# A change to a kernel

A Trainium2 kernel in Tile. Each change is traced through the code before it is run; then its result is given, and at the end why.

## The inputs

From the reference program:

~~~python
D_MODEL = 1024
BATCH = 1
SEQ = 256
DEPTH = 1
CHUNK = 64
CONV_DIM = D_MODEL
CONV_WIDTH = 31
GLA_HEADS = 4
GLA_DK = D_MODEL // 2
GLA_DV = D_MODEL
GLA_HK = GLA_DK // GLA_HEADS
GLA_HV = GLA_DV // GLA_HEADS
GATE_RANK = 16
GATE_TAU = 16.0
N_GROUPS = 8
EXPERTS_PER_GROUP = 8
N_EXPERTS = N_GROUPS * EXPERTS_PER_GROUP
TOP_K = 2
D_EXPERT = D_MODEL // 2
MOE_BLOCK = 128
LN_EPS = 1e-5
RMS_EPS = 1e-6
DEEPNORM_ALPHA = (2.0 * DEPTH) ** 0.25
DEEPNORM_BETA = (8.0 * DEPTH) ** -0.25
IN_SPLITS = (CONV_DIM, CONV_DIM, GLA_DK, GLA_DK, GLA_DV, GLA_DV, GATE_RANK, D_MODEL, D_MODEL)
D_IN_PROJ = sum(IN_SPLITS)
PLE_DIM = 256
EPS = 1e-6
LRU_WIDTH = 1024
LRU_BLOCKS = 8
LRU_BLOCK = LRU_WIDTH // LRU_BLOCKS
LRU_CONV = 4
LRU_C = 8.0
N_HEADS = 8
HEAD_DIM = 128
N_KV_HEADS = 2
GROUP = N_HEADS // N_KV_HEADS
ATTN_WIDTH = N_HEADS * HEAD_DIM
KV_WIDTH = N_KV_HEADS * HEAD_DIM
IDX_HEADS = 8
IDX_DIM = 64
TOPK_MAX = 256
Q_BLOCK = 128
N_BUCKETS = 32
MAX_DISTANCE = 128
D_FF = 3072
def setup_inputs(seed=0):
    out = dict(first_inputs(seed))
    for name, value in second_inputs(seed + 1).items():
        if name != "x":
            out[name + "_2"] = value
    return out
def setup_inputs(seed=0):
    import zlib
    import numpy as np
    out = dict(_drawn_inputs(seed))
    spreads = {}
    factors = {'b_in': 3.885,
     'conv_b': 3.681,
     'conv_ln_g': 2.86,
     'conv_ln_b': 5.34,
     'b_conv_out': 4.132,
     'b_gate_up': 3.554,
     'gla_norm_g': 3.708,
     'b_router_group': 6.873,
     'b_router_expert': 7.423,
     'lru_conv_b_2': 4.165,
     'lru_ba_2': 64.0,
     'lru_bx_2': 43.147,
     'q_norm_2': 8.0,
     'k_norm_2': 8.0,
     'ffn_conv_b_2': 8.0,
     'ple_norm_2': 7.568}
    for name, (base, spread) in spreads.items():
        noise = np.random.default_rng([zlib.crc32(name.encode()), seed]).standard_normal(out[name].shape)
        drawn = base * np.exp(spread * noise) if base else spread * noise
        out[name] = __import__('jax').numpy.asarray(drawn.astype(out[name].dtype))
    for name, factor in factors.items():
        out[name] = (out[name] * factor).astype(out[name].dtype)
    return out
~~~

## The kernel

This version passes the check below. Parts that the changes do not touch are left out, as marked.

~~~python
import math
from contextlib import ExitStack
import numpy as np
import concourse.bass as bass
import concourse.tile as tile
from concourse import mybir
F32 = mybir.dt.float32
F32R = mybir.dt.float32r
I32 = mybir.dt.int32
U32 = mybir.dt.uint32
AF = mybir.ActivationFunctionType
ALU = mybir.AluOpType
AX = mybir.AxisListType
PSUM = bass.MemoryType.PSUM
T = 256
D = 1024
P = 128
KC = D // P
NT = T // P
ALPHA = 2.0 ** 0.25
LN_EPS = 1e-5
RMS_EPS = 1e-6
CW = 31
N_EXP = 64
CAP = 32
N_BLK = 15
N_RING = (4, 9, 4)
def _wT(w):
    n = w.shape[1]
    return np.ascontiguousarray(w.reshape(8, P, n // 256, 256).transpose(2, 1, 0, 3)).reshape(-1, P, 2048)
def _wK(w):
    k, n = w.shape
    return np.ascontiguousarray(w.reshape(k // 512, 4, P, n // 512, 512).transpose(3, 0, 2, 1, 4)).reshape(-1, P, 2048)
def _pcol(v):
    v = np.asarray(v)
    lead = int(np.prod(v.shape[:-1])) if v.ndim > 1 else 1
    a = v.reshape(lead, -1, P)
    return a.transpose(2, 1, 0).reshape(P, -1)
VEC = {}
ROW = {}
CON = {}
def _pack(spec, parts):
    off = 0
    for name, n in parts:
        spec[name] = (off, n)
        off += n
    return off
NVEC = _pack(VEC, [
# ... lines 49 to 53 left out
NROW = _pack(ROW, [
    ("b_k", 512), ("b_v", 1024), ("b_out", 1024),
    ("ln1_g", 1024), ("ln1_b", 1024), ("ln2_g", 1024), ("ln2_b", 1024),
    ("mix_norm", 1024), ("ffn_norm", 1024), ("ple_norm", 1024),
])
NCON = _pack(CON, [("ident", 128), ("sl", 128), ("su", 128), ("cind", 2), ("iota", 64), ("causal", 128), ("buck", 384)])
# ... lines 60 to 66 left out
    def put(name, a):
        o, n = CON[name]
        c[:, o:o + n] = a
# ... lines 70 to 83 left out
def layout(inp):
# ... lines 85 to 90 left out
    def col(n):
        return w_in[:, OFF1[n][0]:OFF1[n][1]]
    def b1(n):
        return g["b_in"][0][OFF1[n][0]:OFF1[n][1]]
# ... lines 95 to 113 left out
    w2 = g["w_in_2"][0]
    lx, lg, qq, kk, vv, qi, ki, wi, ga, gb = np.split(w2, np.cumsum([1024, 1024, 1024, 256, 256, 512, 64, 8, 1024])[:9], axis=1)
    ga, lb = _wT(ga), _wT(g["w_lru_br_2"][0])
    parts = [_wT(lx), _wK(np.concatenate([kk, vv], 1)), _wT(qq), _wT(qi), _wT(lg),
             ga[0:2], lb[0:2], ga[2:4], lb[2:4], _wT(gb), _wT(g["w_attn_br_2"][0]), _wK(g["w_out_2"][0])]
    up = _wT(g["w_up_2"][0])
    for i in range(12):
# ... lines 121 to 141 left out
    out["vec"] = np.ascontiguousarray(np.concatenate([_pcol(vec[n]) for n in VEC], 1))
    row = {
        "b_k": b1("k"), "b_v": b1("v"), "b_out": g["b_out"][0],
        "ln1_g": g["ln1_g"][0], "ln1_b": g["ln1_b"][0],
        "ln2_g": g["ln2_g"][0], "ln2_b": g["ln2_b"][0],
        "mix_norm": g["mix_norm_2"][0], "ffn_norm": g["ffn_norm_2"][0], "ple_norm": g["ple_norm_2"][0],
    }
    out["row"] = np.ascontiguousarray(np.concatenate([row[n] for n in ROW])[None, :])
    out["con"] = consts()
    return out
class Builder:
    def __init__(self, tc, I, ctx, probe=None):
        self.tc, self.nc, self.I = tc, tc.nc, I
# ... lines 155 to 158 left out
        pool = lambda **k: ctx.enter_context(tc.tile_pool(**k))
        self.cpool = pool(name="cpool", bufs=1)
        self.ring = pool(name="ring", bufs=N_RING[0])
        self.small = pool(name="small", bufs=2)
        self.psum = pool(name="psum", bufs=8, space=PSUM)
        self.vec = self.cpool.tile([P, NVEC], F32, tag="vec", name="vec")
        self.con = self.cpool.tile([P, NCON], F32, tag="con", name="con")
        self.ones = self.cpool.tile([P, P], F32, tag="ones", name="ones")
        self.mhalf = self.cpool.tile([P, 8], F32, tag="mhalf", name="mhalf")
        self.x1 = self.cpool.tile([P, NT, D], F32, tag="x1", name="x1")
        self.acc = self.cpool.tile([P, NT, D], F32, tag="acc", name="acc")
        self.gain = self.cpool.tile([P, D], F32, tag="gain", name="gain")
        self.rb = self.cpool.tile([P, 8, T], F32, tag="rb", name="rb")
    def nm(self, s):
        self.n += 1
        return f"{s}_{self.n}"
    def t(self, pool, shape, tag, dt=F32, bufs=None):
        kw = {} if bufs is None else {"bufs": bufs}
        return pool.tile(shape, dt, tag=tag, name=self.nm(tag), **kw)
    def ps(self):
        return self.t(self.psum, [P, 512], "ps")
    def v(self, name, i=0, n=1):
        o, _ = VEC[name]
        return self.vec[:, o + i:o + i + n]
    def c(self, name):
        o, n = CON[name]
        return self.con[:, o:o + n]
    def row(self, pool, name, tag=None, n=None, bufs=None):
        o, w = ROW[name]
        t = self.t(pool, [P, w], tag or name, bufs=bufs)
        self.nc.sync.dma_start(t, self.I["row"][0:1, o:o + w].to_broadcast([P, w]))
        return t
    def spread_row(self, pool, name):
        nc = self.nc
        o, w = ROW[name]
        t = self.t(pool, [P, w], name)
        nc.scalar.dma_start(t[0:1, :], self.I["row"][0:1, o:o + w])
        for c in range(0, w, 512):
            ps = self.ps()
            nc.tensor.matmul(ps, self.ones[0:1, :], t[0:1, c:c + 512], start=True, stop=True)
            nc.scalar.copy(t[:, c:c + 512], ps)
        return t
    def load_gain(self, name):
        o, w = ROW[name]
        self.nc.sync.dma_start(self.gain, self.I["row"][0:1, o:o + w].to_broadcast([P, w]))
    def load(self, src, pool=None):
        w = self.t(pool or self.ring, [P, 2048], "w")
        self.nc.sync.dma_start(w, src)
        return w
    def next_w(self):
        self.wi += 1
        return self.load(self.W[self.wi - 1])
    def pump(self, n=None):
        if n is None:
            while self.fg or self.bg:
                (self.fg or self.bg).pop(0)()
            return
        if self.fg:
            self.fg.pop(0)()
        for _ in range(min(n, len(self.bg))):
            self.bg.pop(0)()
    def split(self, src, shape, pool, tag="hl"):
        nc = self.nc
        hi = self.t(pool, shape, tag + "h", F32R, bufs=3)
        lo = self.t(pool, shape, tag + "l", F32R, bufs=2)
        nc.scalar.copy(hi, src)
        nc.vector.tensor_tensor(lo, src, hi.bitcast(F32), ALU.subtract)
        self.pump(self.npump)
        return hi, lo
    def split_psum(self, hi, lo, ps):
        self.nc.scalar.copy(hi, ps)
        self.nc.vector.tensor_tensor(lo, ps, hi.bitcast(F32), ALU.subtract)
# ... lines 231 to 266 left out
    def rpow(self, out, src, scale, eps):
        n = out.shape[-1]
        t = self.t(self.small, [P, n], "rp")
        self.nc.vector.tensor_scalar(t, src, scale, eps, ALU.mult, ALU.add)
        self.nc.gpsimd.tensor_tensor(out, t, self.mhalf[:, :n], ALU.pow)
    def ln_stats(self, st, t, c, y):
        self.nc.vector.bn_stats(st[:, t, c, :], y)
    def layer_norm(self, st, t, y, out, g, b):
        nc = self.nc
        mv = self.t(self.small, [P, 2], "bmv")
        nc.vector.bn_aggr(mv, st[:, t].rearrange("p a b -> p (a b)"))
        rs = self.t(self.small, [P, 1], "brs")
        self.rpow(rs, mv[:, 1:2], 1.0, LN_EPS)
        for c in range(2):
            cs = slice(c * 512, (c + 1) * 512)
            nc.vector.scalar_tensor_tensor(out[:, cs], y[:, cs], mv[:, 0:1], g[:, cs], ALU.subtract, ALU.mult)
        for c in range(2):
            cs = slice(c * 512, (c + 1) * 512)
            nc.vector.scalar_tensor_tensor(out[:, cs], out[:, cs], rs, b[:, cs], ALU.mult, ALU.add)
    def setup(self):
        nc, I = self.nc, self.I
        cp = self.cpool
        self.wsm = self.t(cp, [P, KC, 88], "wsm")
        self.rel = self.t(cp, [32, 8], "rel")
        nc.scalar.dma_start(self.wsm, I["wsm"].rearrange("p (k c) -> p k c", k=KC))
        nc.scalar.dma_start(self.vec, I["vec"])
        nc.scalar.dma_start(self.con, I["con"])
        nc.scalar.dma_start(self.rel, I["rel"])
        nc.vector.memset(self.ones, 1.0)
        nc.vector.memset(self.mhalf, -0.5)
    def block1(self):
        nc, I, tc = self.nc, self.I, self.tc
        self.W, self.wi = I["w1"], 0
        ident = self.c("ident")
        with ExitStack() as es:
            self.hl = es.enter_context(tc.tile_pool(name="hl1", bufs=3, side="right"))
            late = es.enter_context(tc.tile_pool(name="late", bufs=2, side="right"))
            front = es.enter_context(ExitStack())
            s = front.enter_context(tc.tile_pool(name="s1", bufs=5))
            g4 = front.enter_context(tc.tile_pool(name="g4", bufs=1))
            def s8(shape, dt=F32):
                return self.t(s, shape, "s", dt)
            def q4(shape, dt=F32):
                return self.t(g4, shape, "q", dt, bufs=7)
            def e2(shape):
                return self.t(g4, shape, "e", bufs=2)
            self.nq = 7
            xt = self.t(self.ring, [P, 2048], "w")
            nc.sync.dma_start(xt, I["xT"])
            xtv = xt.rearrange("p (k t) -> p k t", k=KC)
# ... lines 317 to 337 left out
            def dec1():
                for t in range(NT):
                    ps = self.ps()
                    lps.append(ps)
                    nc.tensor.matmul(ps, fl[0:17, t * P:(t + 1) * P], gup[0:17, 0:512], start=True, stop=True)
                    nc.scalar.activation(ed[:, t, :], ps, AF.Abs)
                nc.scalar.activation(ed, ed, AF.Exp, scale=-1.0)
            def dec2():
                nc.scalar.activation(ed, ed, AF.Ln, bias=1.0)
                for t in range(NT):
                    nc.vector.scalar_tensor_tensor(la[:, t, :], lps[t], 0.0, ed[:, t, :], ALU.min, ALU.subtract)
                self.probe("la", la)
            def dec3():
                for t in range(NT):
                    ps = self.ps()
                    nc.tensor.matmul(ps, self.c("sl"), la[:, t, :], start=True, stop=True)
                    nc.scalar.activation(ed[:, t, :], ps, AF.Exp, scale=1.0 / 16.0)
            def dec4():
                ps = self.ps()
                psd = ps[:, 0:16].rearrange("p (h n) -> p h n", h=4)
                for h in range(4):
                    for t in range(NT):
                        nc.tensor.matmul(psd[:, h, 2 * t:2 * t + 2], la[:, t, h * P:(h + 1) * P], self.c("cind"), start=True, stop=True)
                nc.scalar.activation(dec, psd, AF.Exp, scale=1.0 / 16.0)
# ... lines 362 to 365 left out
            def conv(m):
                for j in reversed(range(CW)):
                    wj = self.vec[:, cw + m * CW + j:cw + m * CW + j + 1]
                    d = CW - 1 - j
                    a = acc[:, m, d:]
                    if d == 0:
                        self.bg.append(lambda a=a, wj=wj: nc.vector.tensor_scalar(
                            a, u[:, m, :], wj, self.v("conv_b", m), ALU.mult, ALU.add))
                    else:
                        self.bg.append(lambda a=a, wj=wj, d=d: nc.vector.scalar_tensor_tensor(
                            a, u[:, m, :T - d], wj, a, ALU.mult, ALU.add))
            pa = {}
            def ev_g(j, o):
                sg = e2([P, 2, T])
                for i in range(2):
                    m = 2 * j + i
                    nc.scalar.activation(sg[:, i, :], o[:, i, :], AF.Sigmoid, bias=self.v("b_g", m))
                    nc.vector.scalar_tensor_tensor(u[:, m, :], pa[j][:, i, :], self.v("b_a", m), sg[:, i, :], ALU.add, ALU.mult)
                    conv(m)
# ... lines 385 to 388 left out
            kt = q4([P, NT, 512])
            bk = self.row(g4, "b_k", "e", bufs=2)
            def ev_k(t, o):
                nc.vector.tensor_tensor(kt[:, t, :], o, bk, ALU.add)
                nc.vector.tensor_tensor(kt[:, t, :], kt[:, t, :], ed[:, t, :], ALU.mult)
            self.proj_tok(2, xh, xl, ev_k)
            qt = q4([P, 4, T])
            def ev_q(j, o):
                for i in range(2):
                    m = 2 * j + i
                    nc.scalar.activation(qt[:, m, :], o[:, i, :], AF.Identity, bias=bqs[:, m:m + 1], scale=128.0 ** -0.5)
            self.proj_T(2, xh, xl, ev_q)
            rT = s8([P, 8, T])
            def ev_r(j, o):
                for i in range(2):
                    m = 2 * j + i
                    nc.scalar.activation(rT[:, m, :], o[:, i, :], AF.Silu, bias=self.v("b_r", m))
                    nc.scalar.activation(rT[:, m, :], rT[:, m, :], AF.Copy, scale=self.v("gla_g", m))
            self.proj_T(4, xh, xl, ev_r)
            vt = self.x1
            bv = self.row(g4, "b_v", "q", bufs=7)
            for c in range(2):
                cs = slice(c * 512, (c + 1) * 512)
                self.proj_tok(2, xh, xl, lambda t, o: nc.vector.tensor_tensor(vt[:, t, cs], o, bv[:, cs], ALU.add))
            oh, ol = self.t(late, [P, 8, T], "m", F32R), self.t(late, [P, 8, T], "m", F32R)
            states, pso, rso = [], {}, {}
            def state(n):
# ... lines 416 to 447 left out
            def outT(t, hp):
                og = e2([P, 512])
                for i in range(2):
                    nc.scalar.activation(og[:, i * 256:(i + 1) * 256], pso[t, hp][:, i * 256:(i + 1) * 256], AF.Copy,
                                         scale=rso[t][:, 2 * hp + i:2 * hp + i + 1])
                ps = self.ps()
                for i in range(4):
                    nc.tensor.transpose(ps[:, i * P:(i + 1) * P], og[:, i * P:(i + 1) * P], ident)
                fs, ts = slice(4 * hp, 4 * hp + 4), slice(t * P, (t + 1) * P)
                y = e2([P, 4, P])
                nc.vector.tensor_tensor(y, ps.rearrange("p (i t) -> p i t", i=4), rT[:, fs, ts], ALU.mult)
                self.split_psum(oh[:, fs, ts], ol[:, fs, ts], y)
            self.fg += [lambda: state(0), lambda: state(1), lambda: outs(0), lambda: state(2), lambda: state(3), lambda: outs(1)]
            self.fg += [lambda t=t, hp=hp: outT(t, hp) for t in range(NT) for hp in range(2)]
            def gate(b0):
                sg = [q4([P, 4, T]) for _ in range(2)]
                def ev(j, o):
                    for k in range(2):
                        b = b0 + 2 * j + k
                        nc.scalar.activation(sg[j // 2][:, 2 * (j % 2) + k, :], o[:, k, :], AF.Tanh, bias=hb[:, b:b + 1], scale=0.5)
                self.proj_T(4, xh, xl, ev)
                return sg
# ... lines 470 to 473 left out
            self.pump()
            self.probe("conv", acc)
            zs = []
            self.conv_norm(acc, s8, g4, zs)
            m1 = s8([P, 8, T])
            self.proj_T(4, oh, ol, lambda j, o: nc.vector.scalar_tensor_tensor(
                m1[:, 2 * j:2 * j + 2, :], sgb[j // 2][:, 2 * (j % 2):2 * (j % 2) + 2, :], 1.0, o, ALU.add, ALU.mult))
            self.pump()
            zh, zl = zs
            mh, ml = self.t(late, [P, 8, T], "m", F32R), self.t(late, [P, 8, T], "m", F32R)
            def ev_c(j, o):
                sv = sga[j // 2][:, 2 * (j % 2):2 * (j % 2) + 2, :]
                js = slice(2 * j, 2 * j + 2)
                yc = e2([P, 2, T])
                for k in range(2):
                    nc.scalar.activation(yc[:, k, :], o[:, k, :], AF.Identity, bias=self.v("b_co", 2 * j + k))
                nc.vector.scalar_tensor_tensor(sv, sv, 1.0, yc, ALU.add, ALU.mult)
                nc.vector.tensor_tensor(m1[:, js, :], m1[:, js, :], sv, ALU.add)
                nc.scalar.copy(mh[:, js, :], m1[:, js, :])
                nc.vector.tensor_tensor(ml[:, js, :], m1[:, js, :], mh[:, js, :].bitcast(F32), ALU.subtract)
            self.proj_T(4, zh, zl, ev_c)
            self.probe("merged", m1)
            front.close()
            self.moe_ctx = ExitStack()
            self.ring2 = self.moe_ctx.enter_context(tc.tile_pool(name="ring2", bufs=N_RING[1]))
            self.load_gain("mix_norm")
            x1 = self.x1
            nc.sync.dma_start(x1, I["x"].rearrange("p (t d) -> p t d", t=NT))
            bo = self.row(late, "b_out", bufs=1)
            ln = self.rb.rearrange("p h (a b) -> p (h a) b", a=1).rearrange("p h b -> p (h b)")
            for i, n in enumerate(("ln1_g", "ln1_b")):
                o, w = ROW[n]
                nc.sync.dma_start(ln[:, i * D:(i + 1) * D], I["row"][0:1, o:o + w].to_broadcast([P, w]))
            for t in range(NT):
                nc.vector.scalar_tensor_tensor(x1[:, t, :], x1[:, t, :], ALPHA, bo, ALU.mult, ALU.add)
            st = self.t(self.small, [P, NT, 2, 6], "bst", bufs=1)
            def ev_o(c, t, o):
                xc = x1[:, t, c * 512:(c + 1) * 512]
                nc.vector.scalar_tensor_tensor(xc, o, 0.5, xc, ALU.mult, ALU.add)
                self.ln_stats(st, t, c, xc)
            for c in range(2):
                self.proj_tok(2, mh, ml, lambda t, o: ev_o(c, t, o))
            for t in range(NT):
                self.layer_norm(st, t, x1[:, t, :], x1[:, t, :], ln[:, 0:D], ln[:, D:2 * D])
            self.probe("x1", x1)
    def conv_norm(self, acc, s8, g4, zs):
        nc = self.nc
        bc = lambda v: v.rearrange("p (o t) -> p o t", o=1).to_broadcast([P, 4, T])
        mean, rstd = self.t(g4, [P, T], "mean"), self.t(g4, [P, T], "rstd")
        pv = []
        def n1():
            ps = self.ps()
            for m in range(8):
                nc.tensor.matmul(ps[:, :T], self.ones, acc[:, m, :], start=(m == 0), stop=(m == 7))
            nc.scalar.mul(mean, ps[:, :T], 1.0 / D)
            pv.append(self.ps())
        def n2(h):
            hs = slice(4 * h, 4 * h + 4)
            nc.vector.tensor_tensor(acc[:, hs, :], acc[:, hs, :], bc(mean), ALU.subtract)
            sq = self.t(g4, [P, 4, T], "q", bufs=self.nq)
            nc.scalar.activation(sq, acc[:, hs, :], AF.Square)
            for m in range(4):
                nc.tensor.matmul(pv[0][:, :T], self.ones, sq[:, m, :], start=(h == 0 and m == 0), stop=(h == 1 and m == 3))
        def n3():
            nc.vector.tensor_scalar(rstd, pv[0][:, :T], 1.0 / D, LN_EPS, ALU.mult, ALU.add)
            nc.scalar.activation(rstd, rstd, AF.Sqrt)
            nc.vector.reciprocal(rstd, rstd)
            zs.extend([s8([P, 8, T], F32R), s8([P, 8, T], F32R)])
        def n4(h):
            zh, zl = zs
            hs = slice(4 * h, 4 * h + 4)
            nc.vector.tensor_tensor(acc[:, hs, :], acc[:, hs, :], bc(rstd), ALU.mult)
            for m in range(4 * h, 4 * h + 4):
                nc.scalar.activation(acc[:, m, :], acc[:, m, :], AF.Silu, bias=self.v("cln_b", m), scale=self.v("cln_g", m))
            nc.scalar.copy(zh[:, hs, :], acc[:, hs, :])
            nc.vector.tensor_tensor(zl[:, hs, :], acc[:, hs, :], zh[:, hs, :].bitcast(F32), ALU.subtract)
        self.fg += [n1, lambda: n2(0), lambda: n2(1), n3, lambda: n4(0), lambda: n4(1)]
    def route(self, q):
        nc = self.nc
        ident = self.c("ident")
        x1T = self.acc.rearrange("p t (k c) -> p (t k) c", c=T)
        for t in range(NT):
            for b in range(2):
                ps = self.ps()
                for i in range(4):
                    f = 4 * b + i
                    nc.tensor.transpose(ps[:, i * P:(i + 1) * P], self.x1[:, t, f * P:(f + 1) * P], ident)
                eng = nc.vector.tensor_copy if t and b else nc.scalar.copy
                eng(x1T[:, 4 * b:4 * b + 4, t * P:(t + 1) * P], ps.rearrange("p (i t) -> p i t", i=4))
        ps = self.ps()
        for k in range(KC):
            nc.tensor.matmul(ps[:72, :T], self.wsm[:, k, 16:88], x1T[:, k, :], start=(k == 0), stop=(k == KC - 1))
        lgT = self.t(q, [72, T], "lgT")
        nc.scalar.activation(lgT, ps[:72, :T], AF.Identity, bias=self.v("b_rt")[0:72])
        ps = self.ps()
        for t in range(NT):
            nc.tensor.transpose(ps[:, t * 72:(t + 1) * 72], lgT[:, t * P:(t + 1) * P], ident[0:72, 0:72])
        lg = self.t(q, [P, NT, 72], "lg")
        nc.vector.tensor_copy(lg, ps[:, :NT * 72].rearrange("p (t c) -> p t c", t=NT))
        def sm(shape, tag):
            return self.t(q, shape, tag)
        B8 = [P, NT, 8]
        last = lambda a: a.rearrange("p (t o) -> p t o", o=1).to_broadcast(B8)
        io8 = self.c("iota")[:, 0:8].rearrange("p (o e) -> p o e", o=1).to_broadcast(B8)
        cand = sm(B8, "cand")
        im = sm([P, NT], "im")
        def first_max(src, tag):
            m, oh = sm([P, NT], tag + "m"), sm(B8, tag + "o")
            nc.vector.tensor_reduce(m, src, AX.X, ALU.max)
            nc.vector.tensor_tensor(cand, src, last(m), ALU.is_equal)
            nc.vector.scalar_tensor_tensor(cand, cand, -100.0, io8, ALU.mult, ALU.add)
            nc.vector.tensor_reduce(im, cand, AX.X, ALU.min)
            nc.vector.tensor_tensor(oh, cand, last(im), ALU.is_equal)
            return m, oh
        gl = lg[:, :, 0:8]
        gm, oh = first_max(gl, "g")
        tmp = sm([P, NT, 8, 8], "tmp")
        for t in range(NT):
            nc.vector.tensor_tensor(tmp[:, t], lg[:, t, 8:72].rearrange("p (g e) -> p e g", g=8),
                                    oh[:, t, :].rearrange("p (o g) -> p o g", o=1).to_broadcast([P, 8, 8]), ALU.mult)
        el = sm(B8, "el")
        nc.vector.tensor_reduce(el, tmp, AX.X, ALU.add)
        v1, e1 = first_max(el, "a")
        nc.vector.scalar_tensor_tensor(el, e1, -3.0e38, el, ALU.mult, ALU.add)
        v2, e2 = first_max(el, "b")
        ee = sm(B8, "ee")
        nc.vector.tensor_tensor(ee, e1, e2, ALU.add)
        ind = sm([P, NT, 64], "ind")
        def spread(out, e, t):
            nc.vector.tensor_tensor(out.rearrange("p (g e) -> p g e", g=8),
                                    oh[:, t, :].rearrange("p (g o) -> p g o", o=1).to_broadcast([P, 8, 8]),
                                    e[:, t, :].rearrange("p (o e) -> p o e", o=1).to_broadcast([P, 8, 8]), ALU.mult)
        for t in range(NT):
            spread(ind[:, t, :], ee, t)
        rk = self.rk
        ps = self.ps()
        nc.tensor.matmul(ps[:, 0:64], self.c("su"), ind[:, 0, :], start=True, stop=True)
        nc.tensor.matmul(ps[:, 64:128], self.c("su"), ind[:, 1, :], start=True, stop=False)
        nc.tensor.matmul(ps[:, 64:128], self.ones, ind[:, 0, :], start=False, stop=True)
        nc.vector.scalar_tensor_tensor(rk, ps[:, 0:128].rearrange("p (t e) -> p t e", t=NT), 1.0, ind, ALU.add, ALU.mult)
        nc.vector.tensor_scalar(rk, rk, -1.0, None, ALU.add)
        d, se, w1 = sm([P, NT], "d"), sm([P, NT], "se"), sm([P, NT], "w1")
        ex = sm(B8, "ex")
        nc.vector.tensor_tensor(ex, gl, last(gm), ALU.subtract)
        nc.scalar.activation(ex, ex, AF.Exp)
# ... lines 619 to 626 left out
        for t in range(NT):
            spread(self.wt[:, t, :], e1, t)
        ps = self.ps()
        nc.tensor.matmul(ps[:, :64], self.ones, ind[:, 0, :], start=True, stop=False)
        nc.tensor.matmul(ps[:, :64], self.ones, ind[:, 1, :], start=False, stop=True)
        cnt = sm([P, 64], "cnt")
        nc.vector.tensor_copy(cnt, ps[:, :64])
        self.probe("rk", rk)
        self.probe("wt", self.wt)
        return cnt
    def gather(self, G, xg, ne):
        nc = self.nc
        n = ne * CAP
        for k in range(KC):
            ps = self.ps()
            for t in range(NT):
                nc.tensor.matmul(ps[:, :n], self.x1[:, t, k * P:(k + 1) * P], G[:, t, :n], start=(t == 0), stop=(t == NT - 1))
            eng = nc.scalar.copy if k % 2 else nc.vector.tensor_copy
            eng(xg[:, k, :n], ps[:, :n])
    def expert(self, wts, xg, c0, ys, r0, q):
        nc = self.nc
        pa = self.ps()
        for k in range(KC):
            w = wts[k // 2][:, (k % 2) * 1024:(k % 2 + 1) * 1024]
            for j in range(4):
                nc.tensor.matmul(pa[j * 32:(j + 1) * 32, :256], xg[:, k, c0:c0 + CAP], w[:, j * 256:(j + 1) * 256],
                                 start=(k == 0), stop=(k == KC - 1), tile_position=(0, j * 32), skip_group_check=True)
        h = self.t(q, [64, 256], "h")
        nc.scalar.activation(h, pa[0:64, :256], AF.Silu)
        nc.vector.tensor_tensor(h, h, pa[64:128, :256], ALU.mult)
        pt = self.ps()
        for i in range(2):
            nc.tensor.transpose(pt[:, i * 64:(i + 1) * 64], h[:, i * P:(i + 1) * P], self.c("ident")[0:64, 0:64])
        hT = self.t(q, [P, 2, 2, CAP], "hT")
        nc.vector.tensor_copy(hT, pt[:, 0:128].rearrange("p (i a c) -> p i a c", i=2, a=2))
        py = self.ps()
        for k in range(4):
            w = wts[4 + k // 2][:, (k % 2) * 1024:(k % 2 + 1) * 1024]
            for j in range(4):
                nc.tensor.matmul(py[j * 32:(j + 1) * 32, :256], hT[:, k % 2, k // 2, :], w[:, j * 256:(j + 1) * 256],
                                 start=(k == 0), stop=(k == 3), tile_position=(0, j * 32), skip_group_check=True)
        for j in range(4):
            eng = nc.scalar.copy if j % 2 else nc.vector.tensor_copy
            eng(ys[r0:r0 + CAP, j * 256:(j + 1) * 256], py[j * 32:(j + 1) * 32, :256])
    def combine(self, WT, ys, rows=P, st=None):
        nc = self.nc
        for t in range(NT):
            for c in range(2):
                ps = self.ps()
                cs = slice(c * 512, (c + 1) * 512)
                nc.tensor.matmul(ps, WT[:rows, t * P:(t + 1) * P], ys[:rows, cs], start=True, stop=True)
                nc.vector.tensor_tensor(self.acc[:, t, cs], self.acc[:, t, cs], ps, ALU.add)
                if st is not None:
                    self.ln_stats(st, t, c, self.acc[:, t, cs])
    def moe(self):
        nc, tc = self.nc, self.tc
        wm = self.I["wm"]
        with ExitStack() as es:
            es.enter_context(self.moe_ctx)
            pool = lambda **k: es.enter_context(tc.tile_pool(side="right", **k))
            q = pool(name="mq", bufs=2)
            s = pool(name="ms", bufs=1)
            self.rk = self.t(s, [P, NT, 64], "rk", bufs=1)
            self.wt = self.t(s, [P, NT, 64], "wt", bufs=1)
            r3 = es.enter_context(ExitStack())
            ring3 = r3.enter_context(tc.tile_pool(name="ring3", bufs=N_RING[2], side="right"))
            with tc.tile_pool(name="mr", bufs=1, side="right") as mr:
                cnt = self.route(mr)
                rk, wt = self.rk, self.wt
                for t in range(NT):
                    nc.scalar.mul(self.acc[:, t, :], self.x1[:, t, :], ALPHA)
                tabs = self.moe_rest_tables(cnt, s)
            iota = self.c("iota")
            turn = [self.ring] * N_RING[0] + [self.ring2] * N_RING[1] + [ring3] * N_RING[2]
            def load(src, i):
                return self.load(src, turn[i % len(turn)])
            lg, lb = self.spread_row(s, "ln2_g"), self.spread_row(s, "ln2_b")
            nl = 0
            for g in range(16):
                gs = slice(g * 4, (g + 1) * 4)
                G = self.t(s, [P, NT, 4 * CAP], "G")
                W = self.t(s, [P, NT, 4 * CAP], "W")
                for t in range(NT):
                    Gv = G[:, t].rearrange("p (e c) -> p e c", c=CAP)
                    nc.vector.tensor_tensor(
                        Gv, iota[:, 0:CAP].rearrange("p (o c) -> p o c", o=1).to_broadcast([P, 4, CAP]),
                        rk[:, t, gs].rearrange("p (e o) -> p e o", o=1).to_broadcast([P, 4, CAP]), ALU.is_equal)
                    nc.vector.tensor_tensor(
                        W[:, t].rearrange("p (e c) -> p e c", c=CAP), Gv,
                        wt[:, t, gs].rearrange("p (e o) -> p e o", o=1).to_broadcast([P, 4, CAP]), ALU.mult)
                xg = self.t(s, [P, KC, 4 * CAP], "xg")
                self.gather(G, xg, 4)
                ps = self.ps()
                for t in range(NT):
                    nc.tensor.transpose(ps[:, t * P:(t + 1) * P], W[:, t, :], self.c("ident"))
                WT = self.t(s, [P, T], "WT")
                nc.scalar.copy(WT, ps[:, :T])
                ys = self.t(s, [P, D], "ys")
                for i in range(4):
                    e = 4 * g + i
                    wts = [load(wm[e, j], nl + j) for j in range(6)]
                    nl += 6
                    self.expert(wts, xg, i * CAP, ys, i * CAP, q)
                    if 5 * e < T:
                        self.early_bias(5 * e, min(5, T - 5 * e), self.rel)
                if g == 15:
                    self.moe_rest(tabs, rk, wt, s, q, load)
                    st = self.t(self.small, [P, NT, 2, 6], "bst", bufs=1)
                    self.combine(WT, ys, st=st)
                else:
                    self.combine(WT, ys)
            self.probe("ffn", self.acc)
            ss = self.t(self.small, [P, NT, 2], "rss")
            for t in range(NT):
                self.layer_norm(st, t, self.acc[:, t, :], self.x1[:, t, :], lg, lb)
                for c in range(2):
                    self.sq_half(ss, t, c)
            self.probe("x2", self.x1)
            r3.close()
            return ss
    def moe_rest_tables(self, cnt, s):
        nc = self.nc
        f = lambda tag: self.t(s, [P, 64], tag, bufs=1)
        nb, st, en, tmp = f("nb"), f("nbs"), f("nbe"), f("nbt")
        nc.vector.tensor_scalar(nb, cnt, float(CAP), None, ALU.is_gt)
        for m in range(2, T // CAP):
            nc.vector.tensor_scalar(tmp, cnt, float(CAP * m), None, ALU.is_gt)
            nc.vector.tensor_tensor(nb, nb, tmp, ALU.add)
        nc.vector.tensor_tensor_scan(en, self.ones[:, 0:64], nb, 0.0, ALU.mult, ALU.add)
        nc.vector.tensor_tensor(st, en, nb, ALU.subtract)
        tot = self.t(s, [P, 1], "ntot", I32, bufs=1)
        nc.vector.tensor_copy(tot, en[:, 63:64])
        jc = self.t(s, [P, 1], "jc", bufs=1)
        nc.vector.memset(jc, 0.0)
        return st, en, tot, jc
    def moe_rest(self, tabs, rk, wt, s, q, load):
        nc, tc = self.nc, self.tc
        st, en, tot, jc = tabs
        iota = self.c("iota")
        total = nc.values_load(tot[0:1, 0:1], min_val=0, max_val=N_BLK)
        with tc.For_i(0, total, 1):
            S = self.t(s, [P, 64], "rS", bufs=1)
            a = self.t(s, [P, 64], "ra", bufs=1)
            nc.vector.tensor_scalar(S, st, jc, None, ALU.is_le)
            nc.vector.tensor_scalar(a, en, jc, None, ALU.is_gt)
            nc.vector.tensor_tensor(S, S, a, ALU.mult)
            ef = self.t(s, [P, 2], "ref", bufs=1)
            ei = self.t(s, [P, 1], "rei", I32, bufs=1)
            nc.vector.tensor_tensor(a, S, iota, ALU.mult)
            nc.vector.tensor_reduce(ef[:, 0:1], a, AX.X, ALU.add)
            nc.vector.tensor_copy(ei, ef[:, 0:1])
            nc.vector.tensor_scalar(a, st, jc, -1.0, ALU.subtract, ALU.mult)
            nc.vector.scalar_tensor_tensor(a, a, 1.0, S, ALU.add, ALU.mult)
            nc.vector.tensor_reduce(ef[:, 1:2], a, AX.X, ALU.add)
            nc.vector.tensor_scalar(ef[:, 1:2], ef[:, 1:2], float(CAP), None, ALU.mult)
            G = self.t(s, [P, NT, CAP], "rG", bufs=1)
            Wr = self.t(s, [P, NT, CAP], "rW", bufs=1)
            rw = self.t(s, [P, NT, 2], "rrw", bufs=1)
            for t in range(NT):
                for i, src in enumerate((rk, wt)):
                    nc.vector.tensor_tensor(a, S, src[:, t, :], ALU.mult)
                    nc.vector.tensor_reduce(rw[:, t, i:i + 1], a, AX.X, ALU.add)
                nc.vector.tensor_tensor(rw[:, t, 0:1], rw[:, t, 0:1], ef[:, 1:2], ALU.subtract)
                nc.vector.tensor_scalar(G[:, t, :], iota[:, 0:CAP], rw[:, t, 0:1], None, ALU.is_equal)
                nc.vector.tensor_scalar(Wr[:, t, :], G[:, t, :], rw[:, t, 1:2], None, ALU.mult)
            nc.vector.tensor_scalar(jc, jc, 1.0, None, ALU.add)
            e = nc.sync.value_load(ei[0:1, 0:1], min_val=0, max_val=N_EXP - 1)
            wts = [load(self.I["wm"][bass.ds(e, 1), j].rearrange("o p c -> (o p) c"), j) for j in range(6)]
            xg = self.t(s, [P, KC, 4 * CAP], "xg")
            self.gather(G, xg, 1)
            ps = self.ps()
            for t in range(NT):
                nc.tensor.transpose(ps[0:CAP, t * P:(t + 1) * P], Wr[:, t, :], self.c("ident"))
            WT = self.t(s, [P, T], "rWT", bufs=1)
            nc.vector.tensor_copy(WT[0:CAP, :], ps[0:CAP, :T])
            ys = self.t(self.ring2, [P, 2048], "w")[:, 0:D]
            self.expert(wts, xg, 0, ys, 0, q)
            self.combine(WT, ys, CAP)
    def early_bias(self, j0, n, rel):
        nc = self.nc
        o, _ = CON["buck"]
        ps = self.ps()
        for i in range(n):
            j = j0 + i
            x = 127 - j if j < 128 else 127 + 128 - (j - 128)
            nc.tensor.matmul(ps[:, i * 8:(i + 1) * 8], self.con[0:32, o + x:o + x + P], rel, start=True, stop=True)
        nc.vector.tensor_copy(self.rb[:, :, j0:j0 + n], ps[:, :n * 8].rearrange("p (j h) -> p h j", h=8))
    def sq_half(self, ss, t, c):
        j = self.ps()
        self.nc.scalar.activation(j, self.x1[:, t, c * 512:(c + 1) * 512], AF.Square, scale=D ** -0.5, accum_out=ss[:, t, c:c + 1])
    def rms_T(self, ss, s8, q):
        nc = self.nc
# ... lines 819 to 824 left out
        for t in range(NT):
            xs = self.t(q, [P, D], "q", bufs=self.nq)
            for b in range(2):
                bs = slice(b * 512, (b + 1) * 512)
                nc.vector.scalar_tensor_tensor(xs[:, bs], self.x1[:, t, bs], rs[:, t:t + 1], self.gain[:, bs], ALU.mult, ALU.mult)
                ps = self.ps()
                for i in range(4):
# ... lines 832 to 853 left out
    def ple(self, c):
        nc = self.nc
        w = self.t(self.ring, [P, 2048], "w")
        nc.sync.dma_start(w[:, 0:1536], self.I["wpp"][c])
        pss = []
        for t in range(NT):
            pss.append(self.ps())
            for k in range(2):
                nc.tensor.matmul(pss[t], w[:, D + k * T + t * P:D + k * T + (t + 1) * P], w[:, k * 512:(k + 1) * 512],
                                 start=(k == 0), stop=(k == 1))
        return pss
    def block2(self, out, ss):
        nc, I, tc = self.nc, self.I, self.tc
        self.W, self.wi = I["w2"], 0
        x = self.x1
        ident = self.c("ident")
        def q4(shape, dt=F32):
            return self.t(qp, shape, "q", dt)
        with ExitStack() as es:
            self.hl = es.enter_context(tc.tile_pool(name="hl2", bufs=3))
            s = es.enter_context(tc.tile_pool(name="s2", bufs=6))
            inner = es.enter_context(ExitStack())
            qp = inner.enter_context(tc.tile_pool(name="q2", bufs=7))
            self.nq = 7
            def s8(shape, dt=F32):
                return self.t(s, shape, "s", dt)
            c8 = self.t(self.small, [P, 8], "c8", bufs=1)
            self.softplus_neg(c8, self.v("lam", 0, 8))
# ... lines 882 to 885 left out
            xh, xl = self.rms_T(ss, s8, qp)
            self.load_gain("ffn_norm")
            at = inner.enter_context(tc.tile_pool(name="at", bufs=1))
            bg = self.bg.append
# ... lines 890 to 893 left out
            def gates(m):
                ua, r, ii = lr[m // 4]
                i = m % 4
                ps = self.ps()
                nc.tensor.matmul(ps[:, 0:T], wab[:, m, :], ua[:, i, :], start=True, stop=True)
                nc.tensor.matmul(ps[:, T:2 * T], wab[:, 8 + m, :], ua[:, i, :], start=True, stop=True)
                nc.scalar.activation(r[:, i, :], ps[:, 0:T], AF.Sigmoid, bias=self.v("ba", m))
                nc.scalar.activation(ii[:, i, :], ps[:, T:2 * T], AF.Sigmoid, bias=self.v("bx", m))
            def tanhs(g):
                ua, r, ii = lr[g]
                nc.vector.tensor_tensor(ii, ii, ua, ALU.mult)
                for i in range(4):
                    nc.scalar.activation(ua[:, i, :], r[:, i, :], AF.Tanh, scale=c8[:, 4 * g + i:4 * g + i + 1])
            def exps(g):
                ua, r, ii = lr[g]
                for i in range(4):
                    nc.scalar.activation(r[:, i, :], r[:, i, :], AF.Exp, scale=nc8[:, 4 * g + i:4 * g + i + 1])
            def mults(g):
                th, a, ii = lr[g]
                mu = q4([P, 4, T])
                nc.vector.tensor_tensor(mu, a, a, ALU.mult)
                nc.vector.scalar_tensor_tensor(th, mu, 1.0, th, ALU.add, ALU.mult)
                nc.scalar.activation(th, th, AF.Sqrt)
                nc.vector.tensor_tensor(ii, th, ii, ALU.mult)
                for i in range(4):
                    nc.vector.tensor_tensor_scan(th[:, i, :], a[:, i, :], ii[:, i, :], 0.0, ALU.mult, ALU.add)
# ... lines 920 to 922 left out
                def ev_x(j, o):
                    for i in range(2):
                        m = 2 * j + i
                        a = ua[:, m % 4, :]
                        for k in (3, 2, 1, 0):
                            wk = self.vec[:, cw + 4 * m + k:cw + 4 * m + k + 1]
                            d = 3 - k
                            if d == 0:
                                nc.scalar.activation(a, o[:, i, :], AF.Identity, bias=self.v("lconv_b", m), scale=wk)
                            else:
                                nc.vector.scalar_tensor_tensor(a[:, d:], o[:, i, :T - d], wk, a[:, d:], ALU.mult, ALU.add)
# ... lines 934 to 945 left out
            def knorm():
                for t in range(NT):
                    ss = self.t(self.small, [P, 2], "kss")
                    rs = self.t(self.small, [P, 2], "krs")
                    for h in range(2):
                        e = self.t(at, [P, P], "ke")
                        nc.scalar.activation(e, kv[:, t, h * P:(h + 1) * P], AF.Square, accum_out=ss[:, h:h + 1])
                    self.rpow(rs, ss, 1.0 / P, RMS_EPS)
                    for h in range(2):
                        nc.vector.tensor_scalar(kv[:, t, h * P:(h + 1) * P], kv[:, t, h * P:(h + 1) * P], rs[:, h:h + 1], None, ALU.mult)
            def ktrans():
                psk = self.ps()
                for t in range(NT):
                    for h in range(2):
                        nc.tensor.transpose(psk[:, h * T + t * P:h * T + (t + 1) * P], kv[:, t, h * P:(h + 1) * P], ident)
                nc.scalar.mul(kT, psk.rearrange("p (h t) -> p h t", h=2), gk)
# ... lines 962 to 964 left out
            def ev_q(j, o):
                nc.vector.tensor_copy(qT[:, 2 * j:2 * j + 2, :], o)
                e = self.t(at, [P, 2, T], "qs", bufs=2)
                nc.scalar.activation(e, o, AF.Square)
                def sums():
                    for m in range(2):
                        for t in range(NT):
                            nc.tensor.matmul(pss[t][:, 2 * j + m:2 * j + m + 1], e[:, m, t * P:(t + 1) * P], self.ones[:, 0:1], start=True, stop=True)
                self.fg += [lambda: None, sums]
            self.proj_T(4, xh, xl, ev_q)
            rq = self.t(at, [P, NT, 8], "rq")
            def qnorm():
                for t in range(NT):
                    self.rpow(rq[:, t, :], pss[t][:, 0:8], 1.0 / P, RMS_EPS)
                nc.vector.tensor_scalar(rq, rq, 128.0 ** -0.5, None, ALU.mult)
# ... lines 980 to 1022 left out
            def top8(t, i):
                n, sc = (t + 1) * P, neg[t]
                m8 = self.t(self.small, [P, 8], "m8")
                nc.vector.max(m8, sc[:, :n])
                nc.vector.match_replace(sc[:, :n], m8, sc[:, :n], -3.4e38)
                if i == 7:
                    cd = sc[:, t * P:n]
                    nc.vector.tensor_scalar(sc[:, :n], sc[:, :n], -3.4e38, None, ALU.is_equal)
                    nc.vector.tensor_tensor(cd, cd, cz, ALU.mult)
                    nc.vector.tensor_scalar(sc[:, :n], sc[:, :n], 1.0, 1.0e30, ALU.subtract, ALU.mult)
# ... lines 1033 to 1036 left out
            def soft(t, h):
# ... lines 1038 to 1040 left out
                L = self.t(at, [P, T], "L", bufs=5)
# ... lines 1042 to 1054 left out
            def probT(t, h):
                L = Ls.pop((t, h))
                pt = self.ps()
                for b in range(t + 1):
                    nc.tensor.transpose(pt[:, b * P:(b + 1) * P], L[:, b * P:(b + 1) * P], ident)
                if t == 0:
                    nc.scalar.copy(PT0[:, h, :], pt[:, :P])
                else:
                    nc.scalar.copy(PT1[:, :, h, :], pt[:, :2 * P].rearrange("p (b t) -> p b t", b=2))
            LAG = 3
# ... lines 1065 to 1078 left out
            def ev_l(j, o):
                i = slice(2 * (j % 2), 2 * (j % 2) + 2)
                js = slice(2 * j, 2 * j + 2)
                gl = self.t(at, [P, 2, T], "qs", bufs=2)
                nc.scalar.activation(gl, o, AF.Gelu_apprx_tanh)
                nc.vector.tensor_tensor(gl, gl, lr[j // 2][0][:, i, :], ALU.mult)
                nc.scalar.copy(yh[:, js, :], gl)
                nc.vector.tensor_tensor(yl[:, js, :], gl, yh[:, js, :].bitcast(F32), ALU.subtract)
# ... lines 1087 to 1113 left out
            def ev_b(j, o):
                m = slice(2 * j, 2 * j + 2)
                sv = sgb[j // 2][:, 2 * (j % 2):2 * (j % 2) + 2, :]
                nc.vector.scalar_tensor_tensor(sv, sv, 1.0, o, ALU.add, ALU.mult)
                nc.vector.tensor_tensor(m1[:, m, :], m1[:, m, :], sv, ALU.add)
                nc.scalar.copy(mh[:, m, :], m1[:, m, :])
                nc.vector.tensor_tensor(ml[:, m, :], m1[:, m, :], mh[:, m, :].bitcast(F32), ALU.subtract)
# ... lines 1121 to 1123 left out
            def ev_o(c, t, o, f):
                xc = x[:, t, c * 512:(c + 1) * 512]
                nc.vector.scalar_tensor_tensor(xc, o, f, xc, ALU.mult, ALU.add)
                self.sq_half(ss, t, c)
# ... lines 1128 to 1131 left out
            qp = es.enter_context(tc.tile_pool(name="q3", bufs=4))
            sf = es.enter_context(tc.tile_pool(name="sf", bufs=2))
            self.nq = 4
            pp = self.acc
            def ple_norm(c):
                pss = self.ple(c)
                r = self.rms_T(ss, s8, qp)
                for t in range(NT):
                    nc.scalar.copy(pp[:, t, c * 512:(c + 1) * 512], pss[t])
                return r
# ... lines 1142 to 1151 left out
                def ev_fg(j, o):
                    for i in range(2):
                        m = 2 * j + i
                        a = gt[:, i, :]
                        for k in (2, 1, 0):
                            wk = self.vec[:, fw + 3 * m + k:fw + 3 * m + k + 1]
                            d = 2 - k
                            if d == 0:
                                nc.scalar.activation(a, o[:, i, :], AF.Identity, bias=self.v("fconv_b", m), scale=wk)
                            else:
                                nc.vector.scalar_tensor_tensor(a[:, d:], o[:, i, :T - d], wk, a[:, d:], ALU.mult, ALU.add)
                    nc.scalar.activation(gt, gt, AF.Gelu_apprx_tanh)
                def ev_fu(j, o):
                    js = slice(2 * (j % 4), 2 * (j % 4) + 2)
                    nc.vector.tensor_tensor(gt, gt, o, ALU.mult)
                    h, l = hh[j // 4][:, js, :], hl[j // 4][:, js, :]
                    nc.scalar.copy(h, gt)
                    nc.vector.tensor_tensor(l, gt, h.bitcast(F32), ALU.subtract)
# ... lines 1170 to 1172 left out
                def __init__(self, ts):
                    self.ts = ts
                def __getitem__(self, i):
                    return self.ts[i[1] // 8][:, i[1] % 8, i[2]]
# ... lines 1177 to 1183 left out
                def ev_p(t, o):
                    e = self.t(qp, [P, 512], "q", bufs=4)
                    nc.scalar.activation(e, o, AF.Sigmoid)
                    nc.vector.tensor_tensor(e, e, pp[:, t, cs], ALU.mult)
                    nc.vector.tensor_tensor(e, e, x[:, t, cs], ALU.add)
                    nc.sync.dma_start(out[t * P:(t + 1) * P, cs], e)
                self.proj_tok(2, xh, xl, ev_p)
def kernel(**inputs):
# ... lines 1192 to 1195 left out
    arrays, I = {}, {}
    for name, a in lay.items():
        arrays[f"in_{name}_dram"] = a
        I[name] = nc.dram_tensor(f"in_{name}_dram", a.shape, mybir.dt.from_np(a.dtype), kind="ExternalInput").ap()
    out = nc.dram_tensor("out_0_dram", (1, T, D), F32, kind="ExternalOutput").ap()
# ... lines 1201 to 1209 left out
~~~

## The check

Each version is built for the chip and then run in the instruction-level simulator with its race detector on. The run must end, and the outputs must be finite and agree with the reference within bounds. A version can fail by a data race, a semaphore race, a deadlock, NaN or inf, wrong values, a read of memory that it has not written, or a refusal by the build. The simulator fills memory that was never written with NaN and refuses most reads of bytes that still belong to an earlier tile. Tile gives a tile its slot at its first write; tiles of one tag take their slots in the order in which the code first writes them, while other ready work may be reordered; a deadlock over slots is found when the kernel is built.

## Change 1, to the kernel above

~~~diff
--- before.py
+++ after.py
@@ -24,7 +24,7 @@
 N_EXP = 64
 CAP = 32
 N_BLK = 15
-N_RING = (4, 9, 4)
+N_RING = (4, 10, 4)
 def _wT(w):
     n = w.shape[1]
     return np.ascontiguousarray(w.reshape(8, P, n // 256, 256).transpose(2, 1, 0, 3)).reshape(-1, P, 2048)
@@ -188,16 +188,14 @@
         t = self.t(pool, [P, w], tag or name, bufs=bufs)
         self.nc.sync.dma_start(t, self.I["row"][0:1, o:o + w].to_broadcast([P, w]))
         return t
-    def spread_row(self, pool, name):
+    def spread_row(self, t, name):
         nc = self.nc
         o, w = ROW[name]
-        t = self.t(pool, [P, w], name)
         nc.scalar.dma_start(t[0:1, :], self.I["row"][0:1, o:o + w])
         for c in range(0, w, 512):
             ps = self.ps()
             nc.tensor.matmul(ps, self.ones[0:1, :], t[0:1, c:c + 512], start=True, stop=True)
             nc.scalar.copy(t[:, c:c + 512], ps)
-        return t
     def load_gain(self, name):
         o, w = ROW[name]
         self.nc.sync.dma_start(self.gain, self.I["row"][0:1, o:o + w].to_broadcast([P, w]))
@@ -496,16 +494,16 @@
             front.close()
             self.moe_ctx = ExitStack()
             self.ring2 = self.moe_ctx.enter_context(tc.tile_pool(name="ring2", bufs=N_RING[1]))
-            self.load_gain("mix_norm")
             x1 = self.x1
             nc.sync.dma_start(x1, I["x"].rearrange("p (t d) -> p t d", t=NT))
-            bo = self.row(late, "b_out", bufs=1)
+            self.load_gain("b_out")
             ln = self.rb.rearrange("p h (a b) -> p (h a) b", a=1).rearrange("p h b -> p (h b)")
             for i, n in enumerate(("ln1_g", "ln1_b")):
                 o, w = ROW[n]
                 nc.sync.dma_start(ln[:, i * D:(i + 1) * D], I["row"][0:1, o:o + w].to_broadcast([P, w]))
             for t in range(NT):
-                nc.vector.scalar_tensor_tensor(x1[:, t, :], x1[:, t, :], ALPHA, bo, ALU.mult, ALU.add)
+                nc.vector.scalar_tensor_tensor(x1[:, t, :], x1[:, t, :], ALPHA, self.gain, ALU.mult, ALU.add)
+            self.load_gain("mix_norm")
             st = self.t(self.small, [P, NT, 2, 6], "bst", bufs=1)
             def ev_o(c, t, o):
                 xc = x1[:, t, c * 512:(c + 1) * 512]
@@ -551,6 +549,14 @@
     def route(self, q):
         nc = self.nc
         ident = self.c("ident")
+        room = [0]
+        def sm(shape, tag):
+            n = int(np.prod(shape[1:]))
+            room[0] += n
+            a = q[:, room[0] - n:room[0]]
+            for i, d in enumerate(shape[:1:-1]):
+                a = a.rearrange("p (x y) -> p x y", y=d) if i == 0 else a.rearrange("p (x z) y -> p x z y", z=d)
+            return a
         x1T = self.acc.rearrange("p t (k c) -> p (t k) c", c=T)
         for t in range(NT):
             for b in range(2):
@@ -563,15 +569,13 @@
         ps = self.ps()
         for k in range(KC):
             nc.tensor.matmul(ps[:72, :T], self.wsm[:, k, 16:88], x1T[:, k, :], start=(k == 0), stop=(k == KC - 1))
-        lgT = self.t(q, [72, T], "lgT")
+        lgT = sm([P, T], "lgT")[0:72, :]
         nc.scalar.activation(lgT, ps[:72, :T], AF.Identity, bias=self.v("b_rt")[0:72])
         ps = self.ps()
         for t in range(NT):
             nc.tensor.transpose(ps[:, t * 72:(t + 1) * 72], lgT[:, t * P:(t + 1) * P], ident[0:72, 0:72])
-        lg = self.t(q, [P, NT, 72], "lg")
+        lg = sm([P, NT, 72], "lg")
         nc.vector.tensor_copy(lg, ps[:, :NT * 72].rearrange("p (t c) -> p t c", t=NT))
-        def sm(shape, tag):
-            return self.t(q, shape, tag)
         B8 = [P, NT, 8]
         last = lambda a: a.rearrange("p (t o) -> p t o", o=1).to_broadcast(B8)
         io8 = self.c("iota")[:, 0:8].rearrange("p (o e) -> p o e", o=1).to_broadcast(B8)
@@ -690,17 +694,15 @@
             self.wt = self.t(s, [P, NT, 64], "wt", bufs=1)
             r3 = es.enter_context(ExitStack())
             ring3 = r3.enter_context(tc.tile_pool(name="ring3", bufs=N_RING[2], side="right"))
-            with tc.tile_pool(name="mr", bufs=1, side="right") as mr:
-                cnt = self.route(mr)
-                rk, wt = self.rk, self.wt
-                for t in range(NT):
-                    nc.scalar.mul(self.acc[:, t, :], self.x1[:, t, :], ALPHA)
-                tabs = self.moe_rest_tables(cnt, s)
+            cnt = self.route(self.t(s, [P, D], "ys"))
+            rk, wt = self.rk, self.wt
+            for t in range(NT):
+                nc.scalar.mul(self.acc[:, t, :], self.x1[:, t, :], ALPHA)
+            tabs = self.moe_rest_tables(cnt, s)
             iota = self.c("iota")
             turn = [self.ring] * N_RING[0] + [self.ring2] * N_RING[1] + [ring3] * N_RING[2]
             def load(src, i):
                 return self.load(src, turn[i % len(turn)])
-            lg, lb = self.spread_row(s, "ln2_g"), self.spread_row(s, "ln2_b")
             nl = 0
             for g in range(16):
                 gs = slice(g * 4, (g + 1) * 4)
@@ -730,6 +732,10 @@
                     if 5 * e < T:
                         self.early_bias(5 * e, min(5, T - 5 * e), self.rel)
                 if g == 15:
+                    lgb = self.t(self.ring, [P, 2048], "w")
+                    lg, lb = lgb[:, 0:D], lgb[:, D:]
+                    self.spread_row(lg, "ln2_g")
+                    self.spread_row(lb, "ln2_b")
                     self.moe_rest(tabs, rk, wt, s, q, load)
                     st = self.t(self.small, [P, NT, 2, 6], "bst", bufs=1)
                     self.combine(WT, ys, st=st)
@@ -797,9 +803,9 @@
             ps = self.ps()
             for t in range(NT):
                 nc.tensor.transpose(ps[0:CAP, t * P:(t + 1) * P], Wr[:, t, :], self.c("ident"))
-            WT = self.t(s, [P, T], "rWT", bufs=1)
+            tail = self.t(self.ring2, [P, 2048], "w")
+            ys, WT = tail[:, 0:D], tail[:, D:D + T]
             nc.vector.tensor_copy(WT[0:CAP, :], ps[0:CAP, :T])
-            ys = self.t(self.ring2, [P, 2048], "w")[:, 0:D]
             self.expert(wts, xg, 0, ys, 0, q)
             self.combine(WT, ys, CAP)
     def early_bias(self, j0, n, rel):
~~~

### Trace

1. The diff, in order.
   - `N_RING` becomes (4, 10, 4): ring2 gains one 8192-byte slot per partition, and `turn` grows from 17 to 18 entries.
   - `spread_row` fills a view passed in.
   - `b_out` moves from tag "b_out" in `late` to `self.gain`; the `mix_norm` load comes after the two reads.
   - In `route`, `q` becomes one [P, 1024] tile of tag "ys", and `sm` hands out column ranges of it, `lgT` and `lg` included; pool `mr` goes.
   - `lg`/`lb` become halves of a ring tile `lgb`, written at g == 15 before `moe_rest`.
   - In the dynamic loop, `WT` moves to columns 1024:1280 of the ring2 tile that holds `ys`.

2. Gain. `load_gain("b_out")` writes all 1024 columns by DMA. The two `scalar_tensor_tensor` instructions read `self.gain` whole, [P, 1024] against x1[:, t, :], the shape `bo` had. Could the `mix_norm` DMA land before the second read? Both touch the same tile, so the write-after-read is tracked and the DMA waits for the VectorE reads. No printed line between the two loads wants `mix_norm`; its use is the `self.gain[:, bs]` line of `rms_T`, in block 2. The order holds.

3. Views from `sm`. For [P, 2], `shape[:1:-1]` is empty and a flat [P, 2] remains. For [P, 2, 8] it is [8], giving "p (x y) -> p x y" with y=8. For [P, 2, 8, 8] it is [8, 8]: first p 16 8, then z=8 gives p 2 8 8. For [P, 2, 72] the 144 columns split as 2 x 72. `tmp[:, t]` is [P, 8, 8] and `ind[:, t, :]` is [P, 64], as before. `lgT` is a [P, 256] range cut to 72 partitions; the activation writes exactly those and the transposes read those.

4. Does `room` exceed 1024? lgT 256, lg 144 (400), cand 16 and im 2 (418), the g pair 18 (436), tmp 128 (564), el 16 (580), the a pair 18 (598), the b pair 18 (616), ee 16 (632), ind 128 (760), d, se, w1 6 (766), ex 16 (782), cnt 64 (846). That leaves 178 columns for lines 619 to 626, which are left out and not guessed at. No range is handed out twice, and each printed reader follows a writer of the same range.

5. Lifetime of that tile. Tag "ys" in `s` has one buffer. `cnt` is read in `moe_rest_tables` by the `is_gt` instructions. Then g = 0 creates a new "ys", first written in `expert`. It needs the release of the route tile, whose last printed readers are those VectorE instructions; none of them needs anything of g = 0. `rk` and `wt` are separate tiles, and `st`, `en`, `jc` have their own tags. This opens no cycle.

6. Ring rotation. `turn` is ring 0..3, ring2 4..13, ring3 14..17, matching the pool sizes. Expert 0 loads at 0..5; expert 2 at 12..17 (two in ring2, four in ring3); expert 63 at 378..383, and 378 = 21*18, so positions 0..5: wts[0..3] in ring, wts[4..5] in ring2. Each is read by expert 63 before `lgb` appears in code.

7. `lgb`. Its first write is the ScalarE-queue DMA into row 0, columns 0:1024. It needs a ring slot, freed when the k = 0, 1 matmuls of expert 63 finish. Those depend on loads and `xg` from earlier code. In `spread_row` the K=1 matmul reads t[0:1, c:c+512] and the copy then overwrites that range, row 0 included; the copy needs `ps`, so it follows the read. All 128 rows of both halves get written, 512 columns at a time, each matmul filling one bank.

8. Can the loop starve with `lgb` alive? `lgb` is read by `layer_norm` after the loop, so it keeps one of four ring slots throughout. The loop loads j = 0..3 from `self.ring` and j = 4, 5 from ring2. Three slots serve wts[0..2]; wts[3] needs a fourth. In `expert`, wts[0] is read only at k = 0 and 1, before wts[3] is read at k = 6 and 7. Its release therefore depends on `xg`, wts[0] and a PSUM slot, none of which waits on wts[3]. The DMAs of wts[4] and wts[5] are needed only by `py`. Slots come from a free pool, so a released slot serves the request rather than the one `lgb` holds. An allocator with strict rotation would deadlock here; this is the residual risk. The loop's full barrier covers the next trip.

9. The tail tile. `tail` is first written by `nc.vector.tensor_copy(WT[0:CAP, :], ...)`, columns 1024:1280, rows 0..31. `ys` gets rows 0..31 of columns 0:1024 from the four evacuations. `combine(WT, ys, CAP)` reads `[:32]` of both. Ring2 needs three slots per trip, out of ten. Every byte read has a writer.

10. After the loop. `combine` for g = 15 uses the outer WT and ys in `s`, untouched by the loop. `layer_norm` reads `lg[:, cs]` and `lb[:, cs]` and frees `lgb`. Block 2 may fill three ring slots and then waits on VectorE work that needs none of those loads.

11. Space at the end of block 1, in bytes per partition. cpool: x1, acc, rb 24576; gain 4096; con 3848; ones 512; wsm 2816; mhalf and rel 64; vec left out, about 2000. Ring 32768, ring2 81920, late "m" 16384. If the splits are 8192 each, hl1 is 40960. Sum about 209900, plus about 1600 for small. The Trainium skill's SBUF page gives 224 − 16 = about 208 KiB usable. Room of a little over 1 KiB remains, although NVEC, the split shapes and other hidden tiles leave the total unformed. Against the old version this point grows by 8192 − 4096 = 4096. In the MoE phase ring2's 8192 is offset by the two 4096-byte rows, rWT's 1024 and all of `mr`, so that phase shrinks.

12. Engines. New operands are fp32 SBUF ranges starting at partition 0 and multiples of 4 bytes. PSUM use is unchanged in kind, and GpSimd gains no PSUM operand.

13. Weighing. No certain fault was found. The riskiest new access is the fourth ring load inside the loop while `lgb` stays live; it closes on `w = wts[k // 2]...`, which finishes with wts[0] at k = 1. The tight SBUF total at the end of block 1 is the second risk. The forecast is that the version passes; a slot deadlock or a refusal for space would be the likeliest failures.

Verdict before the run: it passes the check (chance of passing: 80 in 100).

### Result

The version deadlocked.

~~~text
DeadlockException: Deadlock detected!
Tile w_1328_8893 (needed by I-8840, BassTileLoopBlock from kernel.py::773) is waiting for a slot of tag 'w' of pool 'ring' (bufs=4); only 1 of that tag's slots is held (by w_1316_8811), but this control-flow block can't start until as many are free as its body uses.
If the tiles on a line above must be live at the same time, raise bufs= for their tag or give some of them another tag.
  line 1207, in kernel: with tile.TileContext(nc) as tc, ExitStack() as ctx:
~~~

## Trying a fix

The message says that the `For_i` block cannot start until `ring` has as many free slots of tag 'w' as its body uses. Names count it out: after `lgb` come four `ps` of `spread_row`, then `rS`, `ra`, `ref`, `rei`, `rG`, `rW`, `rrw`, then the first `w`. That is 12 on from w_1316, hence w_1328, so the holder w_1316_8811 is `lgb`. The body loads j = 0..3 from `self.ring`: four needed, three free. `lgb` is released only after `layer_norm`, behind the loop. Step 8 let `wts[3]` reuse a slot inside the body, but the demand falls at entry. The change set this off with `lgb = self.t(self.ring, ...)`. `lgb` needs a slot the body never claims: `ring3` has four, expert 63 and the loop use none, and `r3.close()` follows `layer_norm`.

~~~diff
--- before.py
+++ after.py
@@ -733,5 +733,5 @@
                         self.early_bias(5 * e, min(5, T - 5 * e), self.rel)
                 if g == 15:
-                    lgb = self.t(self.ring, [P, 2048], "w")
+                    lgb = self.t(ring3, [P, 2048], "w")
                     lg, lb = lgb[:, 0:D], lgb[:, D:]
                     self.spread_row(lg, "ln2_g")
~~~

With `lgb` in `ring3`, all four `ring` slots can be free at the loop's entry, and `ring2` needs three of ten with nothing held across. The `ring3` slots drain through expert 62's matmuls, which do not wait on the loop. No pool grows. What remains is a fault the deadlock hid, in the views of `route` or the reused "ys" tile; steps 3 to 5 find none in the printed lines. Chance of passing: 88 in 100.

The patched version passed the check.

The run confirms that the build gets past the loop block and that the outputs pass with `lgb` in `ring3`; the patched version was not run on a chip. The patch cures the fault for the check and keeps every part of the change. It gives up one of the four `ring3` slots from g == 15 until `layer_norm`, where the loop wants none. `self.ring2` would also do by count: three slots wanted, nine free.

## Why change 1 failed

By the message, a dynamic loop starts as one block, with all the slots that its body uses free at entry; a release inside the body counts for nothing there. Before change 1, `lg` and `lb` had their own tags in pool `s`, so no slot of `ring` was held across the loop.

On a chip. The build stops while the instructions are being ordered, so no program exists and nothing reaches a chip.

The trace in hindsight. Step 8 went wrong. It asked the right question, "Can the loop starve with `lgb` alive?", and set one held slot of four against four loads, but then credited the slot of wts[0] as freed within the trip. That left out the demand at entry: by the message, the block cannot start until as many slots are free as its body uses. The numbers stood in the printed code: 4 + 1 exceeds `bufs=4` before any release inside counts. Step 8 also tied a possible deadlock to strict rotation, while the message names block entry. Step 13 repeated the false closure. The tight space total of step 11 is shared by the patched version, which built, so it was no fault.

To carry over. When a dynamic loop's body uses a pool tag, count every tile of that tag that is written before the loop, not used in the body and last read after it, add all the slots of that tag the body uses, and compare with `bufs`; do not credit slots released inside the body.
